# A change to a kernel

A Trainium2 kernel in raw Bass. Each change is traced through the code before it is run; then its result is given, and at the end why.

## The inputs

From the reference program:

~~~python
D_MODEL = 1024
BATCH = 1
SEQ = 256
DEPTH = 2
HEAD_DIM = 64
QBLOCK = 128
ROPE_THETA = 10000.0
PLE_DIM = 256
LN_EPS = 1e-5
RMS_EPS = 1e-6
NEG = -1e30
BIG = 1e30
A_HEADS = 8
IDX_HEADS = 8
IDX_DIM = 64
DSA_TOPK_MAX = 256
B_HEADS = 8
CMP_LEN = 32
CMP_STRIDE = 16
SEL_LEN = 32
SEL_BLOCKS_MAX = 8
WINDOW = 512
C_HEADS = 16
FORGET_BIAS_INIT = 3.0
N_EXPERTS = 64
TOP_K = 8
N_GROUPS = 8
TOPK_GROUPS = 4
D_EXPERT = 256
ROUTED_SCALE = 2.5
EXPERT_BLOCK = 256
N_EVEN = (DEPTH + 1) // 2
N_ODD = DEPTH // 2
ALPHA = (2.0 * DEPTH) ** 0.25
BETA = (8.0 * DEPTH) ** -0.25
MIX_A = A_HEADS * HEAD_DIM
MIX_B = B_HEADS * HEAD_DIM
MIX_EVEN = MIX_A + MIX_B
MIX_ODD = C_HEADS * HEAD_DIM
EVEN_SPLITS = (MIX_A, HEAD_DIM, HEAD_DIM, IDX_HEADS * IDX_DIM, IDX_DIM, IDX_HEADS, MIX_B, 6 * HEAD_DIM, 3 * B_HEADS)
EVEN_COLS = sum(EVEN_SPLITS)
ODD_SPLITS = (MIX_ODD, MIX_ODD, MIX_ODD, C_HEADS)
ODD_COLS = sum(ODD_SPLITS)
kernel_name = 'hybrid_dsa_nsa_fox_moe_trunk'
~~~

The reference program's inputs, by name, type and shape:

~~~text
x: float32 [1, 256, 1024]
p: float32 [2, 1, 256, 256]
ev_w_in: float32 [1, 1024, 2144]
ev_b_gate: float32 [1, 24]
ev_cmp_pos_k: float32 [1, 32, 64]
ev_cmp_w1_k: float32 [1, 2048, 64]
ev_cmp_w2_k: float32 [1, 64, 64]
ev_cmp_pos_v: float32 [1, 32, 64]
ev_cmp_w1_v: float32 [1, 2048, 64]
ev_cmp_w2_v: float32 [1, 64, 64]
ev_w_o: float32 [1, 1024, 1024]
od_w_in: float32 [1, 1024, 3088]
od_b_f: float32 [1, 16]
od_w_o: float32 [1, 1024, 1024]
ln1_g: float32 [2, 1024]
ln1_b: float32 [2, 1024]
ln2_g: float32 [2, 1024]
ln2_b: float32 [2, 1024]
router_w: float32 [2, 1024, 64]
router_bias: float32 [2, 64]
exp_w1: float32 [2, 64, 1024, 256]
exp_w3: float32 [2, 64, 1024, 256]
exp_w2: float32 [2, 64, 256, 1024]
sh_w1: float32 [2, 1024, 256]
sh_w3: float32 [2, 1024, 256]
sh_w2: float32 [2, 256, 1024]
ple_w_gate: float32 [2, 1024, 1024]
ple_w_proj: float32 [2, 256, 1024]
ple_norm_g: float32 [2, 1024]
~~~

## The kernel

This version passes the check below. Parts that the changes do not touch are left out, as marked.

~~~python
from contextlib import ExitStack
import numpy as np
import concourse.bass as bass
from concourse import mybir
ALU = mybir.AluOpType
ACT = mybir.ActivationFunctionType
F32 = mybir.dt.float32
F32R = mybir.dt.float32r
BF16 = mybir.dt.bfloat16
AX_X = mybir.AxisListType.X
P = 128
D = 1024
DC = D // P
SEQ = 256
NT = SEQ // P
DEPTH = 2
HD = 64
PLE = 256
LN_EPS = 1e-5
RMS_EPS = 1e-6
NEG = -1e30
TAKEN = -3e38
ALPHA = (2.0 * DEPTH) ** 0.25
SCALE = HD ** -0.5
HEADS = 8
FOX_HEADS = 16
IDX_SCALE = (8 * 64) ** -0.5
TOPK_KEYS = 64
CMP_LEN = 32
CMP_STRIDE = 16
N_CMP = (SEQ - CMP_LEN) // CMP_STRIDE + 1
CMP_PAD = 16
NE = 64
TOP_E = 8
N_GROUPS = 8
TOP_GROUPS = 4
FE = 256
ROUTED_SCALE = 2.5
QA, KA, VA, QI, KI, WI, QB, KC, VC, KS, VS, KW, VW, GB = (
    0, 512, 576, 640, 1152, 1216, 1224, 1736, 1800, 1864, 1928, 1992, 2056, 2120)
EVEN_COLS = 2144
ODD_COLS = 3 * D + FOX_HEADS
SLOTS = 64
PAIRS = NE // 2
OCTETS = NE // 8
OSLOT = 8 * SLOTS
RING = 4
SLOT = 6144
PIECE = 512
UNROLL = 4
EARLY_ROUNDS = 0
C_ID = 0
C_CAUSAL = C_ID + P
C_TRI = C_CAUSAL + SEQ
C_COS = C_TRI + 2 * SEQ
C_SIN = C_COS + NT * 32
C_CCOS = C_SIN + NT * 32
C_CSIN = C_CCOS + 32
C_CBIAS = C_CSIN + 32
C_CVALID = C_CBIAS + NT * CMP_PAD
C_REP = C_CVALID + NT * CMP_PAD
C_BD = C_REP + P
C_DELTA = C_BD + HEADS
C_IOTA = C_DELTA + FOX_HEADS // 2
C_END = C_IOTA + SLOTS
# ... lines 66 to 76 left out
    last = np.arange(N_CMP) * CMP_STRIDE + CMP_LEN - 1
# ... lines 78 to 95 left out
def build_trunk(nc, a, out):
    with ExitStack() as ctx:
        def sb(name, *shape):
            return ctx.enter_context(nc.sbuf_tensor(name, [P, *shape], F32))
        sems = {}
        def sem(name):
            if name not in sems:
                sems[name] = ctx.enter_context(nc.semaphore(name))
            return sems[name]
        ps = ctx.enter_context(nc.psum_tensor("ps", [P, 8, 512], F32))
        ring = sb("ring", RING, SLOT)
        const = sb("const", C_END)
        x_tok = sb("x_tok", NT, D)
        xT = sb("xT", DC, SEQ)
# ... lines 110 to 126 left out
        ident_bf = ctx.enter_context(nc.sbuf_tensor("ident_bf", [P, P], BF16))[:, :]
# ... lines 128 to 134 left out
        small = sb("small", 1024)
# ... lines 136 to 139 left out
        over_int = ctx.enter_context(nc.sbuf_tensor("over_int", [P, 1], mybir.dt.int32))[:, :]
# ... lines 141 to 161 left out
        def xe(odd, c):
            return xe_odd[c // 4][:, c % 4, :] if odd else xe_even[:, c, :]
        def xe_two(odd, c):
            return xe_odd[c // 4][:, c % 4:c % 4 + 2, :] if odd else xe_even[:, c:c + 2, :]
# ... lines 166 to 200 left out
        def static_item(parts, release):
            items.append((parts, release))
        def piece(w, c0, c1):
            n = c1 - c0
            return ((0, DC * n), (DC, n), w.rearrange("(p c) n -> p c n", c=DC)[:, :, c0:c1])
        def piece_by_head(w, c0, c1):
            n = c1 - c0
            return ((0, DC * n), (DC, n), w.rearrange("(c p) n -> p c n", c=DC)[:, :, c0:c1])
# ... lines 209 to 214 left out
        for L in range(DEPTH):
# ... lines 216 to 229 left out
        def release_value(rel):
            what, L, n = rel
            if what == "proj_mm":
                return sem(f"proj_mm{L}"), NT * (n + 1)
            if what == "wo_mm":
                return sem(f"wo_mm{L}"), 2 * (NT - 1) + n + 1
            if what == "shared_down":
                return sem("shared_down"), NT * (L + 1)
            if what == "exp_down":
                return sem("exp_down"), L * PAIRS + n // 2 + 1
            return sem(f"ple_mm{L}"), NT * 2 + n if n else NT
        loaded, down_loaded_at = [], []
        total, down_total = [0] * RING, [0] * RING
        for k, (parts, _) in enumerate(items):
# ... lines 244 to 249 left out
        down_loaded = [sem(f"down_loaded{s}") for s in range(RING)]
        def slot_view(k, n, c):
            return ring[:, k % RING, 0:c * n].rearrange("p (c n) -> p c n", c=c)
        def wait_item(eng, k):
            eng.wait_ge(w_loaded[k % RING], loaded[k])
            if items[k][0] == "shared":
                eng.wait_ge(down_loaded[k % RING], down_loaded_at[k])
        UP_N = DC * FE
        DOWN0 = 2 * UP_N
        def ffn_views(slot):
            w1 = ring[:, slot, 0:UP_N].rearrange("p (c f) -> p c f", c=DC)
            w3 = ring[:, slot, UP_N:2 * UP_N].rearrange("p (c f) -> p c f", c=DC)
            w2 = ring[:, slot, DOWN0:DOWN0 + 2 * D].rearrange("p (c n) -> p c n", c=2)
            return w1, w3, w2
        def by_f(h, t):
            return h.rearrange("p (f n) -> p f n", f=2)[:, :, t * P:(t + 1) * P]
        QKT_BATCHES = [((5, 6, 7, 8), 0), ((9,), 2), ((0, 1, 2, 3), 0), ((4,), 2), ((10, 11, 12, 13), 0), ((14, 15), 2)]
        def rope_views(t, src, n, dst):
            return (proj[:, t, src:src + n * HD].rearrange("p (n h k) -> p n h k", n=n, h=2),
                    roped[:, t, dst * HD:(dst + n) * HD].rearrange("p (n h k) -> p n h k", n=n, h=2),
                    const[:, C_COS + 32 * t:C_COS + 32 * t + 32], const[:, C_SIN + 32 * t:C_SIN + 32 * t + 32])
        def rope(eng, step, src, dst, cs, sn, tmp, rows_=P):
            n = src.shape[1]
            c = cs.unsqueeze(1).unsqueeze(1)
            s = sn.unsqueeze(1).to_broadcast([rows_, n, 32])
            tmp = tmp[0:rows_, 0:n * 32].rearrange("p (n k) -> p n k", n=n)
            step(eng.tensor_tensor(tmp, src[:, :, 1, :], s, ALU.mult))
            step(eng.tensor_tensor(dst, src, c.to_broadcast([rows_, n, 2, 32]), ALU.mult))
            step(eng.tensor_tensor(dst[:, :, 0, :], dst[:, :, 0, :], tmp, ALU.subtract))
            step(eng.tensor_tensor(tmp, src[:, :, 0, :], s, ALU.mult))
            return eng.tensor_tensor(dst[:, :, 1, :], dst[:, :, 1, :], tmp, ALU.add)
        UNITS = {0: [(what, t, g) for t in range(NT) for what in ("sel", "win", "dsa") for g in range(2)],
                 1: [("fox", t, g) for t in range(NT) for g in range(4)]}
        FIRST_UNIT = (0, len(UNITS[0]))
        OUTS = {0: [(7, 0, 3, 4), (6, 0, 5, 0), (7, 1, 9, 4), (6, 1, 11, 0)],
                1: [(6, 0, 1, 0), (7, 0, 3, 4), (6, 1, 5, 0), (7, 1, 7, 4)]}
        CMP_STEP = (6, 12)
        def out_bank(what, g):
            return (6 if g < 2 else 7) if what == "fox" else (6 if what == "dsa" else 7)
        BRANCH = {"sel": (20, 28, VS), "win": (20, 30, VW), "dsa": (0, 8, VA)}
        def n_keys(t):
            return (t + 1) * P
        def unit_slots(g):
            return [4 * g + 2 * j + parity for parity in range(2) for j in range(2)]
        @block.sync
        def _(sp):
            rows_of = "(p c) f -> p (c f)"
            def up_load(slot, w1, w3):
                sp.dma_start(ring[:, slot, 0:UP_N], w1.rearrange(rows_of, c=DC)).then_inc(w_loaded[slot], 16)
                sp.dma_start(ring[:, slot, UP_N:2 * UP_N], w3.rearrange(rows_of, c=DC)).then_inc(w_loaded[slot], 16)
            def down_load(slot, w2):
                sp.dma_start(ring[:, slot, DOWN0:DOWN0 + 2 * D], w2.rearrange(rows_of, c=2)).then_inc(down_loaded[slot], 16)
            def ffn_load(slot, w1, w3, w2):
                up_load(slot, w1, w3)
                down_load(slot, w2)
            def over_load(L, e):
                up = rows_of
                done = sem(f"over_loaded{L}")
                sp.dma_start(ring[:, 0, 0:UP_N], a["exp_w1"][L, e].rearrange(up, c=DC)).then_inc(done, 16)
                sp.dma_start(ring[:, 0, UP_N:2 * UP_N], a["exp_w3"][L, e].rearrange(up, c=DC)).then_inc(done, 16)
                sp.dma_start(ring[:, 0, DOWN0:DOWN0 + 2 * D], a["exp_w2"][L, e].rearrange(up, c=2)).then_inc(done, 16)
            sp.dma_start(x_tok[:, 0, :], a["x"][0, 0:P, :]).then_inc(sem("x_loaded0"), 16)
            sp.dma_start(ident, a["const"][:, C_ID:C_ID + P]).then_inc(sem("ident_loaded"), 16)
            sp.dma_start(x_tok[:, 1, :], a["x"][0, P:SEQ, :]).then_inc(sem("x_loaded1"), 16)
            for L in range(DEPTH):
                k = first_item[L]
                e0 = shared_item[L] + 1
                end = e0 + NE + 3
                while k < end:
                    if k == e0 + UNROLL:
                        with sp.Fori(1, NE // UNROLL) as i:
                            for u in range(0, UNROLL, 2):
                                sp.wait_ge(sem("exp_up"), i * 2 + (L * PAIRS + u // 2 - 1))
                                for v in (u, u + 1):
                                    up_load((e0 + v) % RING, a["exp_w1"][L, i * UNROLL + v], a["exp_w3"][L, i * UNROLL + v])
                                sp.wait_ge(sem("exp_down"), i * 2 + (L * PAIRS + u // 2 - 1))
                                for v in (u, u + 1):
                                    down_load((e0 + v) % RING, a["exp_w2"][L, i * UNROLL + v])
                        k = e0 + NE
                        sp.wait_ge(sem("over_flag"), L + 1)
                        flag = sp.value_load(over_int[0:1, 0:1], min_val=0, max_val=1)
                        with sp.If(flag > 0):
                            sp.wait_ge(sem("exp_down"), (L + 1) * PAIRS)
                            over_load(L, 0)
                            with sp.Fori(1, NE) as e:
                                sp.wait_ge(sem(f"over_added{L}"), e)
                                over_load(L, e)
                            sp.wait_ge(sem(f"over_added{L}"), NE)
                        continue
                    if k >= RING:
                        sp.wait_ge(*release_value(items[k - RING][1]))
                    parts = items[k][0]
                    if parts == "shared":
                        ffn_load(k % RING, a["sh_w1"][L], a["sh_w3"][L], a["sh_w2"][L])
                    elif parts == "expert":
                        e = k - e0
                        ffn_load(k % RING, a["exp_w1"][L, e], a["exp_w3"][L, e], a["exp_w2"][L, e])
                    elif k == 0:
                        (_, (c, n), src), = parts
                        sp.dma_start(slot_view(k, n, c)[:, 0:DC // 2, :], src[:, 0:DC // 2, :]).then_inc(sem("first_half"), 16)
                        sp.dma_start(slot_view(k, n, c)[:, DC // 2:DC, :], src[:, DC // 2:DC, :]).then_inc(w_loaded[0], 16)
                    else:
                        for (lo, hi), (c, n), src in parts:
                            sp.dma_start(slot_view(k, n, c), src).then_inc(w_loaded[k % RING], 16)
                    if k == 0:
                        sp.dma_start(const[:, P:C_END], a["const"][:, P:C_END]).then_inc(sem("const_loaded"), 16)
                    k += 1
            for t in range(NT):
                sp.wait_ge(sem(f"ple_out{DEPTH - 1}"), t + 1)
                sp.dma_start(out[0, t * P:(t + 1) * P, :], x_tok[:, t, :]).then_inc(sem("out_stored"), 16)
            sp.wait_ge(sem("out_stored"), 16 * NT)
        @block.gpsimd
        def _(pool):
            pool.memset(small[:, 0:1024], 0.0).then_inc(sem("small_zero"), 1)
            pool.wait_ge(w_loaded[1], loaded[1])
            pool.dma_start(bgate[:, :], a["ev_b_gate"][0].partition_broadcast(P)).then_inc(sem("bias_loaded"), 16)
            pool.dma_start(fox_b[:, :], a["od_b_f"][0].partition_broadcast(P)).then_inc(sem("bias_loaded"), 16)
            pe_t = qkT[:, 16, 0:2 * HD]
            pool.dma_start(pe_t[0:CMP_LEN, 0:HD], a["ev_cmp_pos_k"][0]).then_inc(sem("cmp_loaded"), 16)
            pool.dma_start(pe_t[0:CMP_LEN, HD:2 * HD], a["ev_cmp_pos_v"][0]).then_inc(sem("cmp_loaded"), 16)
            pool.dma_start(cmp_w1[0:HD], a["ev_cmp_w1_k"][0].rearrange("(l d) f -> d l f", d=HD)).then_inc(sem("cmp_loaded"), 16)
            pool.dma_start(cmp_w1[HD:P], a["ev_cmp_w1_v"][0].rearrange("(l d) f -> d l f", d=HD)).then_inc(sem("cmp_loaded"), 16)
            pool.wait_ge(sem("small_zero"), 1)
            pool.dma_start(small[0:HD, 0:HD], a["ev_cmp_w2_k"][0]).then_inc(sem("cmp_loaded"), 16)
            pool.dma_start(small[0:HD, HD:2 * HD], a["ev_cmp_w2_v"][0]).then_inc(sem("cmp_loaded"), 16)
            def load_layer(L):
                if L == 0:
                    pool.wait_ge(sem("proj_mm0"), 2 * NT)
                else:
                    pool.wait_ge(sem("router_mm"), NT * L)
                    pool.wait_ge(sem("router_dve"), NT * L)
                    pool.wait_ge(sem(f"pT_tp{L - 1}"), NT)
                pool.dma_start(router_w[:, :, :], a["router_w"][L].rearrange("(p c) n -> p c n", c=DC)).then_inc(sem("layer_loaded"), 16)
                pool.dma_start(router_b[:, :], a["router_bias"][L].partition_broadcast(P)).then_inc(sem("layer_loaded"), 16)
                pool.dma_start(p_tok[:, :, :], a["p"][L, 0].rearrange("(t p) n -> p t n", p=P)).then_inc(sem("layer_loaded"), 16)
                load_rows(L, 0)
            def load_rows(L, n):
                g, b = (("ln1_g", "ln1_b"), ("ln2_g", "ln2_b"), ("ple_norm_g", "ple_norm_g"))[n]
                if 3 * L + n:
                    pool.wait_ge(sem("gb_used"), NT * (3 * L + n))
                pool.dma_start(gb_row[:, 0, :], a[g][L].partition_broadcast(P)).then_inc(sem("gb_loaded"), 16)
                pool.dma_start(gb_row[:, 1, :], a[b][L].partition_broadcast(P)).then_inc(sem("gb_loaded"), 16)
            load_layer(0)
            steps = [0]
            def step(ins):
                steps[0] += 1
                ins.then_inc(sem("pool_step"), 1)
                pool.wait_ge(sem("pool_step"), steps[0])
# ... lines 398 to 406 left out
            for L in range(DEPTH):
                if L:
                    load_layer(L)
                for v, (what, t, g) in enumerate(UNITS[L % 2]):
                    K = n_keys(t)
# ... lines 412 to 423 left out
                for t in range(NT):
                    pool.tensor_copy(x_hi[:, t, :].rearrange("p (c n) -> p n c", c=DC),
                                     x_tok[:, t, :].rearrange("p (n c) -> p n c", c=DC)).then_inc(sem("x_split"), 1)
                pool.wait_ge(sem("place_max"), L + 1)
                pool.partition_all_reduce(over_all, over_row, P, bass.bass_isa.ReduceOp.max).then_inc(sem("place_all"), 1)
# ... lines 429 to 432 left out
        def _(pe):
            def transpose_tile(src, t):
                for c in range(DC):
                    ins = pe.transpose(ps[:, 2 * t + c // 4, (c % 4) * P:(c % 4 + 1) * P],
                                       src[:, t, c::DC], ident)
                ins.then_inc(sem("xT_tp"), 1)
            def wait_tile(name, j, t):
                pe.wait_ge(sem(name + "_act"), NT * j + t + 1)
                if t > 0:
                    pe.wait_ge(sem(name + "_dve"), (NT - 1) * j + t)
            def attention(L):
                units = UNITS[L % 2]
                U, B = len(units), FIRST_UNIT[L]
                opened = set()
                for u in range(U + 4):
                    if u < U:
                        what, t, g = units[u]
                        K = n_keys(t)
# ... lines 451 to 488 left out
                    if u >= 4:
# ... lines 490 to 493 left out
                        if t and (bank, t) not in opened:
                            n = [e[0:2] for e in OUTS[L]].index((bank, 0))
                            pe.wait_ge(sem("oT_act" if n % 2 == 0 else "oT_dve"), 2 * L + n // 2 + 1)
                        probs = pT[:, v % 2, 0:4 * (t + 1) * P].rearrange("p (s c k) -> p s c k", s=4, c=t + 1)
                        first = (bank, t) not in opened
                        opened.add((bank, t))
                        c0 = (2 * g % 4) * P
                        for c in range(t + 1):
                            if what == "fox":
                                for j in range(2):
                                    for half in range(2):
                                        h = unit_slots(g)[2 * half + j]
                                        ins = pe.matmul(ps[half * HD:(half + 1) * HD, bank, c0 + j * P:c0 + (j + 1) * P],
                                                        v_fox[:, c, h * HD:(h + 1) * HD], probs[:, 2 * half + j, c, :],
                                                        start=first and c == 0 and j == 0, stop=c == t, skip_group_check=True)
                            else:
                                for half in range(2):
                                    ins = pe.matmul(ps[half * HD:(half + 1) * HD, bank, c0:c0 + 2 * P],
                                                    proj[:, c, BRANCH[what][2]:BRANCH[what][2] + HD],
                                                    probs[:, 2 * half:2 * half + 2, c, :],
                                                    start=first and c == 0, stop=c == t, skip_group_check=True)
                        ins.then_inc(sem("pv_mm"), 1)
                    if u >= U:
                        i = u - U
                        if i == 0:
                            pe.wait_ge(sem("oT_act"), 2 * L + 1)
                            pe.wait_ge(sem("oT_dve"), 2 * L + 1)
                            pe.wait_ge(sem("sc_biased"), B + U)
                        wo(L, 0, i // 2, range(4 * (i % 2), 4 * (i % 2) + 4))
                pe.wait_ge(sem("oT_act"), 2 * L + 2)
                pe.wait_ge(sem("oT_dve"), 2 * L + 2)
                wo(L, 1, 0, range(DC))
                pe.wait_ge(sem("ln1_out"), NT * L + 1)
                transpose_tile(x_tok, 0)
                wo(L, 1, 1, range(DC))
            def wo(L, t, n, chunks):
                k = shared_item[L] - 2 + n
                if t == 0 and 0 in chunks:
                    wait_item(pe, k)
                w = slot_view(k, PIECE, DC)
                for c in chunks:
                    ins = pe.matmul(ps[:, 2 * t + n, :], xT[:, c, t * P:(t + 1) * P], w[:, c, :],
                                    start=(c == 0), stop=(c == DC - 1))
                if DC - 1 in chunks:
                    ins.then_inc(sem(f"wo_mm{L}"), 1)
            pe.wait_ge(sem("ident_loaded"), 16)
            for L in range(DEPTH):
                if L % 2 == 0:
                    for t in range(NT):
                        if L == 0:
                            pe.wait_ge(sem(f"x_loaded{t}"), 16)
                        else:
                            pe.wait_ge(sem(f"ple_out{L - 1}"), t + 1)
                        transpose_tile(x_tok, t)
                    for t in range(NT):
                        wait_tile("xT", 3 * L, t)
                if L % 2 == 0:
                    def project_first():
                        c0, c1 = proj_pieces[0][0]
                        w = slot_view(0, c1 - c0, DC)
                        for half in range(2):
                            if half == 0:
                                pe.wait_ge(sem("first_half"), 16)
                            else:
                                wait_item(pe, 0)
                            for t in range(NT):
                                for c in range(half * DC // 2, (half + 1) * DC // 2):
                                    ins = pe.matmul(ps[:, 4 + t, 0:c1 - c0], xT[:, c, t * P:(t + 1) * P],
                                                    w[:, c, :], start=(c == 0), stop=(c == DC - 1))
                                if half == 1:
                                    ins.then_inc(sem(f"proj_mm{L}"), 1)
                    def project(j):
                        c0, c1 = proj_pieces[0][j]
                        k = first_item[L] + j
                        wait_item(pe, k)
                        w = slot_view(k, c1 - c0, DC)
                        for t in range(NT):
                            if j >= 2:
                                pe.wait_ge(sem(f"proj_t{t}_{L}"), j - 1)
                            for c in range(DC):
                                ins = pe.matmul(ps[:, 4 + (2 * j + t) % 4, 0:c1 - c0], xT[:, c, t * P:(t + 1) * P],
                                                w[:, c, :], start=(c == 0), stop=(c == DC - 1))
                            ins.then_inc(sem(f"proj_mm{L}"), 1)
                    def transpose_pairs(m):
                        blocks, bank = QKT_BATCHES[m]
                        for n, b in enumerate(blocks):
                            for t in range(NT):
                                ins = pe.transpose(ps[:, bank + n // 2, (n % 2) * SEQ + t * P:(n % 2) * SEQ + (t + 1) * P],
                                                   roped[:, t, b * P:(b + 1) * P], ident)
                        ins.then_inc(sem("qkT_tp"), 1)
                    project_first()
                    for j in range(1, 3):
                        project(j)
                    pe.wait_ge(sem("const_loaded"), 16)
                    pe.wait_ge(sem("roped_dsa"), 1)
                    pe.wait_ge(sem("dup"), 1)
                    transpose_pairs(0)
                    transpose_pairs(1)
                    project(3)
                    for t in range(NT):
                        pe.wait_ge(sem(f"proj_t{t}_0"), 4)
# ... lines 595 to 600 left out
                    for n in range(NT * HEADS):
# ... lines 602 to 605 left out
                        pe.matmul(ps[:, n % 4, 0:n_keys(t)], qkT[r, (10 + h) // 2, t * P:(t + 1) * P],
                                  qkT[r, 9, 0:n_keys(t)], start=True, stop=True).then_inc(sem("idx_mm"), 1)
                    pe.wait_ge(sem("cmp_blk"), 1)
                    for l in range(CMP_LEN):
# ... lines 610 to 628 left out
                    pe.matmul(ps[:, 6, 0:HD], const[0:CMP_PAD, C_REP:C_REP + P], small[0:CMP_PAD, 384:448],
                              start=True, stop=True).then_inc(sem("cmp_rep"), 1)
                    pe.wait_ge(sem("roped_nsa"), 3)
                    pe.wait_ge(sem("dup"), 4)
# ... lines 633 to 643 left out
                else:
                    kf, kq = first_item[L], first_item[L] + 1
                    pe.wait_ge(sem(f"ple_out{L - 1}"), 1)
                    transpose_tile(x_tok, 0)
                    for t in range(NT):
                        wait_tile("xT", 3 * L, t)
                        if t == 0:
                            wait_item(pe, kf)
                            wait_item(pe, kq)
                        w = slot_view(kf, FOX_HEADS, DC)
                        for c in range(DC):
                            ins = pe.matmul(ps[:, 6, t * FOX_HEADS:(t + 1) * FOX_HEADS], xT[:, c, t * P:(t + 1) * P],
                                            w[:, c, :], start=(c == 0), stop=(c == DC - 1))
                        ins.then_inc(sem(f"proj_mm{L}"), 1)
                        w = slot_view(kq, PIECE, DC)
                        for b in range(4):
                            if b == 2 and t == 0:
                                pe.wait_ge(sem(f"ple_out{L - 1}"), 2)
                                transpose_tile(x_tok, 1)
                            for c in range(DC):
# ... lines 664 to 666 left out
                            if t == NT - 1 and b % 2 == 1:
                                ins.then_inc(sem(f"proj_mm{L}"), 1)
                    for j in range(1, 4):
                        k = first_item[L] + 1 + j
                        wait_item(pe, k)
                        w = slot_view(k, PIECE, DC)
                        for half in range(2):
                            if j >= 2:
                                pe.wait_ge(sem(f"proj_t{half}_{L}"), j - 1)
                            for b in range(2):
                                for c in range(DC):
                                    ins = pe.matmul(ps[:, (2 * j + half) % 4, b * SEQ:(b + 1) * SEQ],
                                                    w[:, c, (2 * half + b) * P:(2 * half + b + 1) * P], xT[:, c, :],
                                                    start=(c == 0), stop=(c == DC - 1))
                            ins.then_inc(sem(f"proj_mm{L}"), 1)
                    pe.wait_ge(sem("logf"), 1)
                    for c in range(NT):
# ... lines 684 to 686 left out
                    for j in range(2):
# ... lines 688 to 690 left out
                        for t in range(NT):
                            pe.wait_ge(sem(f"proj_t{t}_{L}"), j + 3)
                            for c in range(DC):
                                ins = pe.matmul(ps[:, (2 * j + t) % 4, :], xT[:, c, t * P:(t + 1) * P],
                                                w[:, c, :], start=(c == 0), stop=(c == DC - 1))
                            ins.then_inc(sem(f"proj_mm{L}"), 1)
                    pe.wait_ge(sem(f"proj_t0_{L}"), 6)
                    pe.wait_ge(sem(f"proj_t1_{L}"), 6)
# ... lines 699 to 701 left out
                def up_all(slot):
                    w1, w3, _ = ffn_views(slot)
                    for b, w in enumerate((w1, w3)):
                        for f in range(2):
                            for c in range(DC):
                                ins = pe.matmul(ps[:, 4 + b, f * SEQ:(f + 1) * SEQ], w[:, c, f::2],
                                                xT[:, c, :], start=(c == 0), stop=(c == DC - 1))
                    return ins
                def up_tile(slot, t, between):
                    w1, w3, _ = ffn_views(slot)
                    for b, w in enumerate((w1, w3)):
                        if b == 1 and t == 0:
                            between()
                        for f in range(2):
                            for c in range(DC):
                                ins = pe.matmul(ps[:, 4 + t, (2 * b + f) * P:(2 * b + f + 1) * P], w[:, c, f::2],
                                                xT[:, c, t * P:(t + 1) * P], start=(c == 0), stop=(c == DC - 1))
                    return ins
                def down_all(slot, tiles=range(NT)):
                    _, _, w2 = ffn_views(slot)
                    for t in tiles:
                        for half in range(2):
                            for f in range(2):
                                ins = pe.matmul(ps[:, 2 * t + half, :], h_all[:, f * SEQ + t * P:f * SEQ + (t + 1) * P],
                                                w2[:, f, half * PIECE:(half + 1) * PIECE], start=(f == 0), stop=(f == 1))
                    return ins
                def router(t, L=L):
                    if t == 0:
                        pe.wait_ge(sem("layer_loaded"), 48 * (L + 1))
                        pe.wait_ge(sem("var_ready"), 3 * NT * L + NT)
                    for c in range(DC):
                        ins = pe.matmul(ps[:, 6 + t, 0:NE], xT[:, c, t * P:(t + 1) * P], router_w[:, c, :],
                                        start=(c == 0), stop=(c == DC - 1))
                    ins.then_inc(sem("router_mm"), 1)
                def between(L=L):
                    router(0)
                    pe.wait_ge(sem("ln1_out"), NT * L + 2)
                    transpose_tile(x_tok, 1)
                wait_item(pe, ks)
                wait_tile("xT", 3 * L + 1, 0)
                up_tile(ks % RING, 0, between).then_inc(sem("shared_up"), 1)
                wait_tile("xT", 3 * L + 1, 1)
                router(1)
                up_tile(ks % RING, 1, None).then_inc(sem("shared_up"), 1)
# ... lines 746 to 757 left out
                def gather(o, j, bank=0):
                    if j == 0:
                        pe.wait_ge(sem("sel_built"), o + (O0 + 1))
                    for c in range(2):
                        for t in range(NT):
                            for part in (x_hi, x_lo):
                                ins = pe.matmul(ps[:, bank + c, :], part[:, t, (2 * j + c) * P:(2 * j + c + 1) * P], sel[:, t, :],
                                                start=(t == 0 and part is x_hi), stop=(t == NT - 1 and part is x_lo))
                    ins.then_inc(sem("gathered"), 1)
                def sel_transpose(m, o, u, first=False):
                    if u == 0:
                        pe.wait_ge(sem("sel_bf_built"), o + (O0 + 1))
# ... lines 770 to 778 left out
                    ins.then_inc(sem("selT_tp"), 1)
                def exp_up(m, o, odd, u, par, first):
                    if u == 0:
                        pe.wait_ge(sem("xe_copied"), 4 * o + (4 * O0 + 4))
# ... lines 783 to 793 left out
                def h_transpose(m):
                    pe.wait_ge(sem("exp_h"), m + (M0 + 1))
                    pe.wait_ge(sem("selT_copied"), m + (M0 + 1))
                    for f in range(2):
                        ins = pe.transpose(ps[:, 3, f * P:(f + 1) * P], h_exp[:, f::2], ident)
                    ins.then_inc(sem("hT_tp"), 1)
                def exp_down(m, par, first):
                    for b in range(2):
                        k = ks + 1 + 2 * par + b
# ... lines 803 to 816 left out
                    ins.then_inc(sem("exp_down"), 1)
                def scatter(m, t, par, first, bank=6):
                    if t == 0:
                        pe.wait_ge(sem("y_split"), m + (M0 + 1))
                    if bank == 6 and not (first and t == 0):
                        pe.wait_ge(sem("y_added"), 2 * m + (2 * M0 + t))
                    for half in range(2):
                        for part in (y_hi, y_lo):
                            ins = pe.matmul(ps[:, bank + half, :], selT[:, par, t * P:(t + 1) * P],
                                            part[:, half * PIECE:(half + 1) * PIECE],
                                            start=(part is y_hi), stop=(part is y_lo))
                    ins.then_inc(sem("scattered"), 1)
                def pe_step(m, o, odd, u, gather_next=True, selT_next=True, scatter_last=True, first=False):
                    par = u % 2
                    for b in range(2):
# ... lines 832 to 904 left out
                for t in range(NT):
                    wait_tile("xT", 3 * L + 2, t)
                    for n in range(2):
                        if n == 1 and t == 0:
# ... lines 909 to 918 left out
        def _(act):
            def copy_T(name, count, t):
                banks = 2 if t == 0 else 1
                act.wait_ge(sem("xT_tp"), count + t + 1)
                act.activation(xT[:, 0:4 * banks, t * P:(t + 1) * P],
                               ps[:, 2 * t:2 * t + banks, :].rearrange("p b (c n) -> p (b c) n", c=4),
                               ACT.Copy).then_inc(sem(name), 1)
            def attention(L):
                units = UNITS[L % 2]
                U, B = len(units), FIRST_UNIT[L]
                for u in range(U + 4):
# ... lines 930 to 938 left out
                    if u < U:
                        what, t, g = units[u]
                        K = n_keys(t)
# ... lines 942 to 950 left out
                    for n, (bank, t, last, c0) in enumerate(OUTS[L]):
                        if n % 2 == 0 and u == last + 4:
                            act.wait_ge(sem("pv_mm"), B + last + 1)
                            act.activation(xT[:, c0:c0 + 4, t * P:(t + 1) * P],
                                           ps[:, bank, :].rearrange("p (c n) -> p c n", c=4), ACT.Copy).then_inc(sem("oT_act"), 1)
            rs_count = [0]
            def rsqrt_guess():
                rs_count[0] += 1
                act.wait_ge(sem("var_ready"), rs_count[0])
                act.activation(rstd, var_eps, ACT.Sqrt).then_inc(sem("rstd_guess"), 1)
            tp = 0
            for L in range(DEPTH):
# ... lines 963 to 965 left out
                if L % 2 == 0:
                    def copy_piece(j):
                        c0, c1 = proj_pieces[0][j]
                        for t in range(NT):
                            act.wait_ge(sem(f"proj_mm{L}"), 2 * j + t + 1)
                            act.activation(proj[:, t, c0:c1], ps[:, 4 + (2 * j + t) % 4, 0:c1 - c0], ACT.Copy)\
                               .then_inc(sem(f"proj_t{t}_{L}"), 1)
                    def duplicate(name, need, src):
                        act.wait_ge(sem(name), need)
                        act.activation(roped[:, :, (src + 1) * HD:(src + 2) * HD], roped[:, :, src * HD:(src + 1) * HD],
                                       ACT.Copy).then_inc(sem("dup"), 1)
                    def copy_pairs(m):
                        blocks, bank = QKT_BATCHES[m]
                        n = len(blocks)
                        act.wait_ge(sem("qkT_tp"), m + 1)
                        act.activation(qkT[:, blocks[0]:blocks[0] + n, :],
                                       ps[:, bank:bank + 2, :].rearrange("p b (c n) -> p (b c) n", c=2)[:, 0:n, :],
                                       ACT.Copy).then_inc(sem("qkT_copied"), 1)
# ... lines 984 to 1012 left out
                else:
# ... lines 1014 to 1019 left out
                    for j in range(4):
                        act.wait_ge(sem(f"proj_mm{L}"), NT + 2 * j + 1)
                        act.activation(qkT[:, 4 * j:4 * j + 2, :], ps[:, 2 * j % 4, :], ACT.Copy)\
                           .then_inc(sem(f"proj_t0_{L}"), 1)
                    for j in range(2):
                        act.wait_ge(sem(f"proj_mm{L}"), NT + 8 + 2 * j + 1)
                        act.activation(v_fox[:, 0, j * PIECE:(j + 1) * PIECE], ps[:, 2 * j, :], ACT.Copy)\
                           .then_inc(sem(f"proj_t0_{L}"), 1)
                attention(L)
                def shared_silu(t):
                    act.wait_ge(sem("shared_up"), NT * L + t + 1)
                    act.activation(by_f(h_silu_all, t), ps[:, 4 + t, 0:SEQ].rearrange("p (f n) -> p f n", f=2), ACT.Silu)\
                       .then_inc(sem("shared_silu"), 1)
# ... lines 1033 to 1048 left out
                def later(m, n):
                    return M0 > 0 or not isinstance(m, int) or m >= n
                O0 = L * OCTETS
                def xe_copy(o, odd, j, bank=0):
                    act.wait_ge(sem("gathered"), 4 * o + (4 * O0 + j + 1))
                    if j == 0 and later(o, 2):
                        act.wait_ge(sem("exp_up"), 4 * o + (M0 - 4))
                    act.activation(xe_two(odd, 2 * j), ps[:, bank:bank + 2, :], ACT.Copy).then_inc(sem("xe_copied"), 1)
                def silu(m):
                    act.wait_ge(sem("exp_up"), m + (M0 + 1))
                    if later(m, 1):
                        act.wait_ge(sem("exp_h"), m + M0)
                    act.activation(h_silu, ps[:, 2, 0:FE], ACT.Silu).then_inc(sem("exp_silu"), 1)
                def hT_copy(m):
                    act.wait_ge(sem("hT_tp"), m + (M0 + 1))
                    if later(m, 1):
                        act.wait_ge(sem("exp_down"), m + M0)
                    act.activation(hT, ps[:, 3, 0:2 * P].rearrange("p (f n) -> p f n", f=2), ACT.Copy).then_inc(sem("hT_copied"), 1)
                def selT_copy(m, par):
                    act.wait_ge(sem("selT_tp"), m + (M0 + 1))
                    if later(m, 2):
                        act.wait_ge(sem("scattered"), 2 * m + (2 * M0 - 2))
                    if later(m, 2):
                        act.wait_ge(sem("exp_h"), m + (M0 - 1))
                    act.activation(selT[:, par, :], ps[:, 3, 0:SEQ // 2].bitcast(BF16), ACT.Copy)
                    for b in range(2):
                        rows_b = slice(b * SLOTS, (b + 1) * SLOTS)
                        ins = act.activation(gate_parts[rows_b], ps[rows_b, 3, SEQ + b:SEQ + 6:2], ACT.Copy,
                                             accum_out=slot_gate[rows_b, par:par + 1])
                    ins.then_inc(sem("selT_copied"), 1)
                def y_high(m):
                    act.wait_ge(sem("exp_down"), m + (M0 + 1))
                    if later(m, 1):
                        act.wait_ge(sem("scattered"), 2 * m + 2 * M0)
                    act.activation(y_hi[:, :], ps[:, 4:6, :], ACT.Copy).then_inc(sem("y_high"), 1)
                def act_step(m, o, odd, u, gather_next=True, selT_next=True):
                    silu(m)
                    hT_copy(m)
                    if gather_next:
                        xe_copy(o + 1, not odd, u)
                    y_high(m)
                    if selT_next:
                        selT_copy(m + 1, 1 - u % 2)
# ... lines 1092 to 1134 left out
        def _(dve):
# ... lines 1136 to 1138 left out
            def seq(ins):
                step[0] += 1
                ins.then_inc(chain, 1)
                dve.wait_ge(chain, step[0])
            def copy_T(name, count):
                for t in range(1, NT):
                    dve.wait_ge(sem("xT_tp"), count + t + 1)
                    dve.tensor_copy(xT[:, 4:8, t * P:(t + 1) * P],
                                    ps[:, 2 * t + 1, :].rearrange("p (c n) -> p c n", c=4))\
                       .then_inc(sem(name), 1)
            def topk_round(n):
                t = n // 8
                K = n_keys(t)
                s = selbias[:, t, 0:K]
                causal = const[:, C_CAUSAL + SEQ - K:C_CAUSAL + SEQ]
                if n % 8 == 0:
                    seq(dve.scalar_tensor_tensor(s, s, IDX_SCALE, causal, ALU.mult, ALU.add))
                seq(dve.max(best8, s))
                seq(dve.match_replace(s, best8, s, TAKEN))
                if n % 8 == 7:
                    seq(dve.tensor_scalar(s, s, TAKEN, 1.0, ALU.is_equal, ALU.subtract))
                    seq(dve.scalar_tensor_tensor(s, s, -NEG, causal, ALU.mult, ALU.add))
# ... lines 1161 to 1173 left out
            def attention(L):
                units = UNITS[L % 2]
                U, B = len(units), FIRST_UNIT[L]
                for u in range(U + 4):
                    if u < U:
                        what, t, g = units[u]
                        K = n_keys(t)
# ... lines 1181 to 1213 left out
                    for n, (bank, t, last, c0) in enumerate(OUTS[L]):
                        if n % 2 == 1 and u == last + 4:
                            dve.wait_ge(sem("pv_mm"), B + last + 1)
                            dve.tensor_copy(xT[:, c0:c0 + 4, t * P:(t + 1) * P],
                                            ps[:, bank, :].rearrange("p (c n) -> p c n", c=4)).then_inc(sem("oT_dve"), 1)
            def rsqrt(v, scale, eps):
                rs_count[0] += 1
                dve.tensor_scalar(var_eps, v, scale, eps, ALU.mult, ALU.add).then_inc(sem("var_ready"), 1)
                dve.wait_ge(sem("rstd_guess"), rs_count[0])
                seq(dve.reciprocal(rstd, rstd))
                seq(dve.tensor_scalar(newton, rstd, rstd, var_eps, ALU.mult, ALU.mult))
                seq(dve.tensor_scalar(newton, newton, -0.5, 1.5, ALU.mult, ALU.add))
                seq(dve.tensor_tensor(rstd, rstd, newton, ALU.mult))
# ... lines 1227 to 1242 left out
            tp = 0
            dve.wait_ge(sem("ident_loaded"), 16)
            dve.tensor_copy(ident_bf, ident).then_inc(sem("ident_cast"), 1)
            for L in range(DEPTH):
# ... lines 1247 to 1250 left out
                if L % 2 == 0:
# ... lines 1252 to 1268 left out
                    for n in range(NT * HEADS):
                        t, h = n // HEADS, n % HEADS
                        K = n_keys(t)
# ... lines 1272 to 1292 left out
                    seq(rope(dve, seq, ps[0:N_CMP, 6, 0:HD].rearrange("p (n h k) -> p n h k", n=1, h=2),
                             small[0:N_CMP, 256:320].rearrange("p (n h k) -> p n h k", n=1, h=2),
                             const[0:N_CMP, C_CCOS:C_CCOS + 32], const[0:N_CMP, C_CSIN:C_CSIN + 32],
                             small[:, 192:224], rows_=N_CMP))
                    dve.tensor_copy(small[0:N_CMP, 320:384], small[0:N_CMP, 256:320]).then_inc(sem("cmp_roped"), 1)
                    dve.wait_ge(sem("cmp_rep"), 1)
                    dve.tensor_copy(small[0:HD, 448:448 + CMP_PAD], ps[0:HD, 7, 0:CMP_PAD])
# ... lines 1300 to 1323 left out
                else:
                    for t in range(NT):
                        dve.wait_ge(sem(f"proj_mm{L}"), t + 1)
                    z = fox_zb
                    dve.tensor_tensor(z.rearrange("p (t n) -> p t n", t=NT), ps[:, 6, 0:NT * FOX_HEADS].rearrange("p (t n) -> p t n", t=NT),
# ... lines 1329 to 1334 left out
                    for j in range(4):
                        dve.wait_ge(sem(f"proj_mm{L}"), NT + 2 * j + 2)
                        dve.tensor_copy(qkT[:, 4 * j + 2:4 * j + 4, :], ps[:, (2 * j + 1) % 4, :].rearrange("p (b n) -> p b n", b=2))\
                           .then_inc(sem(f"proj_t1_{L}"), 1)
# ... lines 1339 to 1347 left out
                    for j in range(2):
                        dve.wait_ge(sem(f"proj_mm{L}"), NT + 8 + 2 * j + 2)
                        dve.tensor_copy(v_fox[:, 1, j * PIECE:(j + 1) * PIECE], ps[:, 2 * j + 1, :])\
                           .then_inc(sem(f"proj_t1_{L}"), 1)
# ... lines 1352 to 1397 left out
                def later(m, n):
                    return M0 > 0 or not isinstance(m, int) or m >= n
                O0 = L * OCTETS
                def one_hot(dst, o):
                    cols = slice(8 * o, 8 * o + 8) if isinstance(o, int) else bass.ds(8 * o, 8)
                    for t in range(NT):
                        ins = dve.tensor_tensor(dst[:, t, :].rearrange("p (e s) -> p e s", e=8),
                                                place[:, t, cols].unsqueeze(2).to_broadcast([P, 8, SLOTS]),
                                                const[:, C_IOTA:C_IOTA + SLOTS].unsqueeze(1).to_broadcast([P, 8, SLOTS]),
                                                ALU.is_equal)
                    return ins
                def sel_build(o):
                    if later(o, 1):
                        dve.wait_ge(sem("gathered"), 4 * o + 4 * O0)
                    one_hot(sel, o).then_inc(sem("sel_built"), 1)
                def sel_bf_build(o):
                    if later(o, 1):
                        dve.wait_ge(sem("selT_tp"), 4 * o + M0)
                    one_hot(sel_bf, o).then_inc(sem("sel_bf_built"), 1)
                def split_gates():
                    g = gates[:, :, :]
                    seq(dve.tensor_copy(gates_bf[:, :, 0, :], g))
                    seq(dve.tensor_tensor(gate_rest, g, gates_bf[:, :, 0, :], ALU.subtract))
                    seq(dve.tensor_copy(gates_bf[:, :, 1, :], gate_rest))
                    dve.tensor_tensor(gates_bf[:, :, 2, :], gate_rest, gates_bf[:, :, 1, :], ALU.subtract)\
                       .then_inc(sem("gates_split"), 1)
                def gate_h(m, par):
                    dve.wait_ge(sem("exp_silu"), m + (M0 + 1))
                    dve.wait_ge(sem("selT_copied"), m + (M0 + 1))
                    if later(m, 1):
                        dve.wait_ge(sem("hT_tp"), m + M0)
                    dve.scalar_tensor_tensor(h_exp, h_silu, slot_gate[:, par:par + 1], ps[:, 2, FE:2 * FE], ALU.mult, ALU.mult)\
                       .then_inc(sem("exp_h"), 1)
                def add_y(m, t, bank=6):
                    dve.wait_ge(sem("scattered"), 2 * m + (2 * M0 + t + 1))
                    if later(m, 1):
                        dve.wait_ge(sem("y_added"), 2 * m + (2 * M0 + t - 1))
                    dve.tensor_tensor(y_acc[:, t, :], ps[:, bank:bank + 2, :].rearrange("p b n -> p (b n)"), y_acc[:, t, :], ALU.add)\
                       .then_inc(sem("y_added"), 1)
                def y_low(m):
                    dve.wait_ge(sem("y_high"), m + (M0 + 1))
                    dve.tensor_tensor(y_lo[:, :], ps[:, 4:6, :].rearrange("p b n -> p (b n)"), y_hi[:, :], ALU.subtract)\
                       .then_inc(sem("y_split"), 1)
                def dve_step(m, o, u, build=True, build_bf=True, add=True):
                    gate_h(m, u % 2)
                    if add:
                        add_y(m - 1, 0)
                    if build and u == 3:
                        sel_build(o + 2)
                    if add:
                        add_y(m - 1, 1)
                    y_low(m)
                    if build_bf and u == 2:
                        sel_bf_build(o + 1)
# ... lines 1452 to 1494 left out
                for t in range(NT):
                    dve.wait_ge(sem("ple_sig"), NT * L + t + 1)
                    seq(dve.tensor_tensor(y_acc[:, t, :], y_acc[:, t, :], roped[:, t, 0:D], ALU.mult))
                    seq(dve.tensor_tensor(x_tok[:, t, :], x_tok[:, t, :], y_acc[:, t, :], ALU.add))
                    dve.engine_nop().then_inc(sem(f"ple_out{L}"), 1)
_INS = ['x', 'p', 'ev_w_in', 'ev_b_gate', 'ev_cmp_pos_k', 'ev_cmp_w1_k', 'ev_cmp_w2_k', 'ev_cmp_pos_v',
        'ev_cmp_w1_v', 'ev_cmp_w2_v', 'ev_w_o', 'od_w_in', 'od_b_f', 'od_w_o', 'ln1_g', 'ln1_b', 'ln2_g', 'ln2_b',
        'router_w', 'router_bias', 'exp_w1', 'exp_w3', 'exp_w2', 'sh_w1', 'sh_w3', 'sh_w2', 'ple_w_gate',
        'ple_w_proj', 'ple_norm_g']
def kernel(**inputs):
# ... lines 1505 to 1510 left out
    for name in _INS + ["const"]:
        v = constant_table() if name == "const" else _np.ascontiguousarray(inputs[name])
        arrays[f"in_{name}_dram"] = v
        aps[name] = nc.dram_tensor(f"in_{name}_dram", v.shape, _mybir.dt.from_np(v.dtype), kind="ExternalInput").ap()
    out = nc.dram_tensor("out_0_dram", (1, SEQ, D), _mybir.dt.float32, kind="ExternalOutput").ap()
# ... lines 1516 to 1519 left out
~~~

## The check

Each version is built for the chip and then run in the instruction-level simulator with its race detector on. The run must end, and the outputs must be finite and agree with the reference within bounds. A version can fail by a data race, a semaphore race, a deadlock, NaN or inf, wrong values, a read of memory that it has not written, or a refusal by the build. The simulator fills memory that was never written with NaN and refuses most reads of bytes that still belong to an earlier tile.

## Change 1, to the kernel above

~~~diff
--- before.py
+++ after.py
@@ -310,7 +310,6 @@
                 sp.dma_start(ring[:, 0, DOWN0:DOWN0 + 2 * D], a["exp_w2"][L, e].rearrange(up, c=2)).then_inc(done, 16)
             sp.dma_start(x_tok[:, 0, :], a["x"][0, 0:P, :]).then_inc(sem("x_loaded0"), 16)
             sp.dma_start(ident, a["const"][:, C_ID:C_ID + P]).then_inc(sem("ident_loaded"), 16)
-            sp.dma_start(x_tok[:, 1, :], a["x"][0, P:SEQ, :]).then_inc(sem("x_loaded1"), 16)
             for L in range(DEPTH):
                 k = first_item[L]
                 e0 = shared_item[L] + 1
@@ -346,7 +345,9 @@
                         ffn_load(k % RING, a["exp_w1"][L, e], a["exp_w3"][L, e], a["exp_w2"][L, e])
                     elif k == 0:
                         (_, (c, n), src), = parts
-                        sp.dma_start(slot_view(k, n, c)[:, 0:DC // 2, :], src[:, 0:DC // 2, :]).then_inc(sem("first_half"), 16)
+                        for c0 in (0, 2):
+                            sp.dma_start(slot_view(k, n, c)[:, c0:c0 + 2, :], src[:, c0:c0 + 2, :]).then_inc(sem(f"first_rows{c0}"), 16)
+                        sp.dma_start(x_tok[:, 1, :], a["x"][0, P:SEQ, :]).then_inc(sem("x_loaded1"), 16)
                         sp.dma_start(slot_view(k, n, c)[:, DC // 2:DC, :], src[:, DC // 2:DC, :]).then_inc(w_loaded[0], 16)
                     else:
                         for (lo, hi), (c, n), src in parts:
@@ -536,32 +537,36 @@
                                     start=(c == 0), stop=(c == DC - 1))
                 if DC - 1 in chunks:
                     ins.then_inc(sem(f"wo_mm{L}"), 1)
-            pe.wait_ge(sem("ident_loaded"), 16)
             for L in range(DEPTH):
                 if L % 2 == 0:
-                    for t in range(NT):
-                        if L == 0:
-                            pe.wait_ge(sem(f"x_loaded{t}"), 16)
-                        else:
-                            pe.wait_ge(sem(f"ple_out{L - 1}"), t + 1)
-                        transpose_tile(x_tok, t)
-                    for t in range(NT):
-                        wait_tile("xT", 3 * L, t)
-                if L % 2 == 0:
+                    def multiply_zeros(n):
+                        for _ in range(n):
+                            pe.matmul(ps[:, 7, :], small[:, 512:512 + P], small[:, 512:1024], start=True, stop=True)
                     def project_first():
                         c0, c1 = proj_pieces[0][0]
                         w = slot_view(0, c1 - c0, DC)
-                        for half in range(2):
-                            if half == 0:
-                                pe.wait_ge(sem("first_half"), 16)
-                            else:
-                                wait_item(pe, 0)
-                            for t in range(NT):
-                                for c in range(half * DC // 2, (half + 1) * DC // 2):
-                                    ins = pe.matmul(ps[:, 4 + t, 0:c1 - c0], xT[:, c, t * P:(t + 1) * P],
-                                                    w[:, c, :], start=(c == 0), stop=(c == DC - 1))
-                                if half == 1:
-                                    ins.then_inc(sem(f"proj_mm{L}"), 1)
+                        def chunks(t, first, last):
+                            for c in range(first, last):
+                                ins = pe.matmul(ps[:, 4 + t, 0:c1 - c0], xT[:, c, t * P:(t + 1) * P],
+                                                w[:, c, :], start=(c == 0), stop=(c == DC - 1))
+                            return ins
+                        pe.wait_ge(sem("small_zero"), 1)
+                        multiply_zeros(3)
+                        pe.wait_ge(sem("ident_loaded"), 16)
+                        pe.wait_ge(sem("x_loaded0"), 16)
+                        transpose_tile(x_tok, 0)
+                        multiply_zeros(5)
+                        wait_tile("xT", 3 * L, 0)
+                        pe.wait_ge(sem("first_rows0"), 16)
+                        chunks(0, 0, 2)
+                        pe.wait_ge(sem("first_rows2"), 16)
+                        chunks(0, 2, 4)
+                        pe.wait_ge(sem("x_loaded1"), 16)
+                        transpose_tile(x_tok, 1)
+                        wait_item(pe, 0)
+                        chunks(0, 4, 8).then_inc(sem(f"proj_mm{L}"), 1)
+                        wait_tile("xT", 3 * L, 1)
+                        chunks(1, 0, 8).then_inc(sem(f"proj_mm{L}"), 1)
                     def project(j):
                         c0, c1 = proj_pieces[0][j]
                         k = first_item[L] + j
~~~

### Trace

1. The hunks in order.
   - Hunk 1 (sync queue, prologue): removes the load of `x_tok[:, 1, :]` that increments `x_loaded1`.
   - Hunk 2 (sync queue, `k == 0`): replaces the one half load on `first_half` by two loads of chunks 0:2 and 2:4 on `first_rows0` and `first_rows2`. The `x_loaded1` load is put after them and before the load of chunks 4:8 on `w_loaded[0]`.
   - Hunk 3 (tensor queue): removes the early `ident_loaded` wait, the two-tile transpose loop and its `wait_tile` loop. It adds `multiply_zeros` (reads `small[:, 512:1024]`, writes bank 7) and rewrites `project_first` with tile 0 ahead of tile 1. Banks 0 to 5 and 7 are touched, with `small_zero`, `xT_act`, `xT_dve` and `proj_mm0`.

2. Coverage of the sync loads. `parts` unpacks to c = 8 and a piece width n. The loop `for c0 in (0, 2)` loads 0:2 and 2:4, and the last load takes `DC // 2:DC`, which is 4:8. All eight chunks of slot 0 are written once. Each of `first_rows0` and `first_rows2` gets one DMA and so reaches 16 only from that DMA. The Trainium skill's DMA page states that only the full 16 means that all the data has landed, and each wait is for 16 on a semaphore of its own.

3. `wait_item(pe, 0)` waits for `loaded[0]` on `w_loaded[0]`. Before the change item 0 raised that semaphore by 16 through one DMA, and it still does, through the same line. The next user of slot 0 is item 4, which is behind `sp.wait_ge(*release_value(items[k - RING][1]))`. The count in lines 244 to 249 is left out, but nothing it depends on has moved.

4. Does the moved `x_loaded1` load reach every reader? Its first reader is `transpose_tile(x_tok, 1)`, directly behind `pe.wait_ge(sem("x_loaded1"), 16)`. The load sits on the sync queue with no wait before it: items at k = 0 skip the `k >= RING` test. No wait can therefore hold it back.

5. Removed waits. The set that went is `ident_loaded`, `x_loaded0`, `x_loaded1`, `ple_out{L-1}` for even L above 0, and `wait_tile` for both tiles. DEPTH is 2, so the even branch runs only with L = 0 and the `ple_out` arm never ran. `ident_loaded` is waited on before the first transpose. Each `x_loaded` precedes its transpose. `wait_tile` for tile 0 precedes the first `chunks(0, ...)`, and for tile 1 precedes `chunks(1, 0, 8)`.

6. Values through `wait_tile`. With j = 0 and t = 0 it waits for `xT_act >= 1` only; ACT's `copy_T` at t = 0 takes `banks = 2`, thus chunks 0 to 7 of tile 0. With t = 1 it waits for `xT_act >= 2` and `xT_dve >= 1`: ACT copies chunks 0:4 from bank 2 and the vector engine copies 4:8 from bank 3. Every chunk that `chunks` reads has a writer behind a wait.

7. Can this order lock up? ACT needs `xT_tp >= 1` for its first copy, given by the first transpose before tensor waits on `xT_act`. Tensor then waits for weights and `x_loaded1`, both free-running. The second transpose gives `xT_tp = 2` before tensor waits for the tile 1 copies. `small_zero` comes from the first pool instruction, which has no wait. The chain has no cycle.

8. Does `xT` race while tile 1 is copied? `chunks(0, 4, 8)` reads `xT[:, c, 0:128]` for c = 4 to 7, while ACT and the vector engine may be writing `xT[:, c, 128:256]`. The bytes are disjoint. `chunks(1, ...)` is behind both copies.

9. Banks during that overlap. The tile 0 transposes fill banks 0 and 1; tile 1 fills 2 and 3. `chunks(0, ...)` writes bank 4, `chunks(1, ...)` bank 5, the zero products bank 7. ACT may read banks 0 and 1 while tensor writes 7 or 4, and banks 2 and 3 are read while tensor writes 4. No bank is held by two engines at once, so no collision arises under the Trainium skill's PSUM rule.

10. Is the sum in bank 4 kept across the interruption? c = 0 has `start=True`, c = 1 to 7 do not, and c = 7 has `stop=True`. Between c = 3 and c = 4 come eight transposes into banks 2 and 3. The Trainium skill says that `first_mm` clears bits only over the 2 KiB bank it writes, so bank 4 keeps its bits and keeps accumulating. The order of c within a tile is unchanged, so values are too.

11. The new operands of `multiply_zeros`. `small[:, 512:512 + P]` is 128 by 128 fp32 and `small[:, 512:1024]` is 128 by 512, with output `ps[:, 7, :]` of 512 fp32, exactly one bank. Moving size and bank limit are kept. The written bytes come from `pool.memset(small[:, 0:1024], 0.0)`, and `pe.wait_ge(sem("small_zero"), 1)` stands ahead, so no NaN is read. The pool DMAs into `small` after the memset touch columns 0 to 128 only.

12. Could another engine later write columns 512 to 1023 while these reads are open? The printed users of `small` are 0:128, 192:224, 256:384, 384:448 and 448:464. Any user of the upper half in the left-out lines cannot be identified. The last zero product is issued before the tile 1 transposes and all of `proj_mm0`, and matmuls complete in program order by the Trainium skill, so later work gated on these follows the reads.

13. What of the stale zeros in bank 7? `project(1)` writes bank 4 + (2 + 1) % 4 = 7 at t = 1 with `start=True` at c = 0, on the same engine. Nobody reads bank 7 before ACT's `copy_piece(1)`, which waits for `proj_mm0 >= 4`. The zeros are overwritten.

14. `proj_mm0` counts. `chunks(0, 4, 8)` gives 1, `chunks(1, 0, 8)` gives 2; `copy_piece(0)` waits for 1 and reads bank 4, then 2 and reads bank 5. Increments come from one engine in order, so each value has one meaning. Banks 4 and 5 are rewritten only by `project(2)`, which has `j >= 2` and waits for `proj_t{t}_0 >= 1`.

15. Forecast. The riskiest new access is the zero product reading `small[:, 512:1024]`, and `pe.wait_ge(sem("small_zero"), 1)` closes it on the writing side. The interrupted sum in bank 4 is closed by the bank scope of the clear. The remaining doubt is a hidden early writer of the upper half of `small`; nothing printed points to one. The changed version should pass.

Verdict before the run: it passes the check (chance of passing: 90 in 100).

### Result

The version passed the check. It also gave the right result on a Trainium2 chip.

## Why change 1 passed

A near version failed with a semaphore race:

~~~text
SemaphoreRace: PE (I-595) waits for semaphore $110 first_half >= 16, which can be met by SP (I-62) (incremented it to 16) and also by SP (I-63) (incremented it to 32): on hardware the wait may pass after either.
~~~

From that version to this one:

~~~diff
--- before.py
+++ after.py
@@ -347,5 +347,5 @@
                         (_, (c, n), src), = parts
                         for c0 in (0, 2):
-                            sp.dma_start(slot_view(k, n, c)[:, c0:c0 + 2, :], src[:, c0:c0 + 2, :]).then_inc(sem("first_half"), 16)
+                            sp.dma_start(slot_view(k, n, c)[:, c0:c0 + 2, :], src[:, c0:c0 + 2, :]).then_inc(sem(f"first_rows{c0}"), 16)
                         sp.dma_start(x_tok[:, 1, :], a["x"][0, P:SEQ, :]).then_inc(sem("x_loaded1"), 16)
                         sp.dma_start(slot_view(k, n, c)[:, DC // 2:DC, :], src[:, DC // 2:DC, :]).then_inc(w_loaded[0], 16)
@@ -538,5 +538,4 @@
                 if DC - 1 in chunks:
                     ins.then_inc(sem(f"wo_mm{L}"), 1)
-            pe.wait_ge(sem("ident_loaded"), 16)
             for L in range(DEPTH):
                 if L % 2 == 0:
@@ -554,11 +553,12 @@
                         pe.wait_ge(sem("small_zero"), 1)
                         multiply_zeros(3)
+                        pe.wait_ge(sem("ident_loaded"), 16)
                         pe.wait_ge(sem("x_loaded0"), 16)
                         transpose_tile(x_tok, 0)
                         multiply_zeros(5)
                         wait_tile("xT", 3 * L, 0)
-                        pe.wait_ge(sem("first_half"), 16)
+                        pe.wait_ge(sem("first_rows0"), 16)
                         chunks(0, 0, 2)
-                        pe.wait_ge(sem("first_half"), 32)
+                        pe.wait_ge(sem("first_rows2"), 16)
                         chunks(0, 2, 4)
                         pe.wait_ge(sem("x_loaded1"), 16)
~~~

The weak point is the split of one weight load into separately awaited pieces. `chunks(0, 0, 2)` may start once chunks 0:2 of the slot are in, `chunks(0, 2, 4)` once chunks 2:4 are in. The line that keeps it right is `.then_inc(sem(f"first_rows{c0}"), 16)`: each DMA has its own semaphore, so `first_rows0 >= 16` can be met by one load only.

The near version used `sem("first_half")` for both loads and waited for 16, then 32. Its message says that the wait for 16 can be met by I-62 (incremented it to 16) and also by I-63 (incremented it to 32). The message thus points to the deciding rule: a wait must not be meetable by an increment that it does not count, unless that increment is ordered after the wait or after the increments that it counts. The Trainium skill's DMA page gives the hardware ground: two DMAs in flight on one semaphore mix their partial increments, so 16 need not mean that the first has landed.

The rest holds by other lines. `pe.wait_ge(sem("small_zero"), 1)` precedes the zero products, and the partial sum in bank 4 survives eight transposes because the PSUM page confines the `first_mm` clear to the bank written.

The trace in hindsight. Step 2 decided it: one DMA per semaphore, each awaited at the full 16. Two remarks are false without bearing on the outcome. Step 9: "ACT may read banks 0 and 1 while tensor writes 7 or 4" is wrong for bank 4, since `wait_tile("xT", 3 * L, 0)` waits for `xT_act >= 1`, after that copy, before the first write to bank 4. Step 14: banks 4 and 5 are "rewritten only by `project(2)`" is wrong, since `up_tile` also writes `ps[:, 4 + t, ...]`; `project(2)` is the first printed rewriter. Step 5's list of the waits that went is also incomplete: it leaves out the wait on `first_half`, whose place the waits on `first_rows0` and `first_rows2` take, and `wait_item(pe, 0)`, which was moved to just before `chunks(0, 4, 8)`; both are present in the new code, so nothing follows from the gap. Step 12's doubt about an unseen user of the upper half of `small` rested on left-out lines; the simulator run reported no race there, and the chip run gave the right result.

To carry over. When one load is split into pieces that are awaited separately, check that each piece in flight increments its own semaphore, so that no wait can be met by another piece's increments.
